# A change to a kernel

A Trainium2 kernel in Tile. Each change is traced through the code before it is run; then its result is given, and at the end why.

## The inputs

From the reference program:

~~~python
D_MODEL = 1024
BATCH = 1
SEQ = 256
DEPTH = 1
HEAD_DIM = 64
N_HEADS_A = 8
DILATED_PATTERNS = ((128, 1), (512, 4), (2048, 16))
N_HEADS_B = 4
DIFF_V_DIM = 2 * HEAD_DIM
WIDTH_A = N_HEADS_A * HEAD_DIM
WIDTH_B = N_HEADS_B * DIFF_V_DIM
N_ALIBI_HEADS = N_HEADS_A + N_HEADS_B
ALIBI_IDX_A = (0, 1, 3, 4, 6, 7, 9, 10)
ALIBI_IDX_B = (2, 5, 8, 11)
IN_SIZES = (WIDTH_A, WIDTH_A, WIDTH_A,
            N_HEADS_B * 2 * HEAD_DIM, N_HEADS_B * 2 * HEAD_DIM, WIDTH_B,
            D_MODEL, D_MODEL)
IN_TOTAL = sum(IN_SIZES)
Q_BLOCK = 128
MASK_VALUE = -1e30
N_EXPERTS = 32
TOP_K = 4
D_EXPERT = D_MODEL
SWIGLU_ALPHA = 1.702
SWIGLU_LIMIT = 7.0
MOE_BLOCK = 256
LN_EPS = 1e-5
SUBLN_EPS = 1e-5
DEEPNORM_ALPHA = (2.0 * DEPTH) ** 0.25
DEEPNORM_BETA = (8.0 * DEPTH) ** -0.25
kernel_name = "hybrid_dilated_diffattn_moe_encoder"
_drawn_inputs = setup_inputs
def setup_inputs(seed: int = 0) -> dict:
    key = jax.random.key(seed)
    ks = jax.random.split(key, 24)
    f32 = jnp.float32
    def nrm(k, shape, scale):
        return jax.random.normal(k, shape, f32) * scale
    col_scale = np.ones((IN_TOTAL,), np.float32)
    offs = np.concatenate([[0], np.cumsum(IN_SIZES)])
    col_scale[offs[2]:offs[3]] = DEEPNORM_BETA
    col_scale[offs[5]:offs[6]] = DEEPNORM_BETA
    return {
        "x": jax.random.normal(ks[0], (BATCH, SEQ, D_MODEL), f32),
        "w_in": nrm(ks[1], (DEPTH, D_MODEL, IN_TOTAL), D_MODEL ** -0.5) * jnp.asarray(col_scale),
        "b_in": nrm(ks[2], (DEPTH, IN_TOTAL), 0.01),
        "lambda_q1": nrm(ks[3], (DEPTH, HEAD_DIM), 0.1),
        "lambda_k1": nrm(ks[4], (DEPTH, HEAD_DIM), 0.1),
        "lambda_q2": nrm(ks[5], (DEPTH, HEAD_DIM), 0.1),
        "lambda_k2": nrm(ks[6], (DEPTH, HEAD_DIM), 0.1),
        "subln_g": 1.0 + nrm(ks[7], (DEPTH, DIFF_V_DIM), 0.02),
        "w_proj_a": nrm(ks[8], (DEPTH, WIDTH_A, D_MODEL), WIDTH_A ** -0.5),
        "w_proj_b": nrm(ks[9], (DEPTH, WIDTH_B, D_MODEL), WIDTH_B ** -0.5),
        "w_out": nrm(ks[10], (DEPTH, D_MODEL, D_MODEL), D_MODEL ** -0.5 * DEEPNORM_BETA),
        "b_out": nrm(ks[11], (DEPTH, D_MODEL), 0.01),
        "ln1_g": 1.0 + nrm(ks[12], (DEPTH, D_MODEL), 0.02),
        "ln1_b": nrm(ks[13], (DEPTH, D_MODEL), 0.02),
        "w_router": nrm(ks[14], (DEPTH, D_MODEL, N_EXPERTS), D_MODEL ** -0.5),
        "b_router": nrm(ks[15], (DEPTH, N_EXPERTS), 0.01),
        "w_up": nrm(ks[16], (DEPTH, N_EXPERTS, D_MODEL, 2 * D_EXPERT), D_MODEL ** -0.5),
        "b_up": nrm(ks[17], (DEPTH, N_EXPERTS, 2 * D_EXPERT), 0.01),
        "w_down": nrm(ks[18], (DEPTH, N_EXPERTS, D_EXPERT, D_MODEL), D_EXPERT ** -0.5 * DEEPNORM_BETA),
        "b_down": nrm(ks[19], (DEPTH, N_EXPERTS, D_MODEL), 0.01),
        "ln2_g": 1.0 + nrm(ks[20], (DEPTH, D_MODEL), 0.02),
        "ln2_b": nrm(ks[21], (DEPTH, D_MODEL), 0.02),
    }
def setup_inputs(seed=0):
    import zlib
    import numpy as np
    out = dict(_drawn_inputs(seed))
    spreads = {}
    factors = {'lambda_q1': 4.454,
     'lambda_k1': 3.542,
     'lambda_q2': 41.794,
     'subln_g': 6.367,
     'b_out': 4.079,
     'b_router': 4.124,
     'b_up': 8.0,
     'b_down': 8.0,
     'ln2_g': 8.695,
     'ln2_b': 8.113}
    for name, (base, spread) in spreads.items():
        noise = np.random.default_rng([zlib.crc32(name.encode()), seed]).standard_normal(out[name].shape)
        drawn = base * np.exp(spread * noise) if base else spread * noise
        out[name] = __import__('jax').numpy.asarray(drawn.astype(out[name].dtype))
    for name, factor in factors.items():
        out[name] = (out[name] * factor).astype(out[name].dtype)
    return out
~~~

## The kernel

This version passes the check below. Parts that the changes do not touch are left out, as marked.

~~~python
import math
from contextlib import ExitStack
import numpy as np
import concourse.bass as bass
import concourse.tile as tile
from concourse import mybir
from concourse._compat import with_exitstack
F32 = mybir.dt.float32
F32R = mybir.dt.float32r
BF16 = mybir.dt.bfloat16
I32 = mybir.dt.int32
AF = mybir.ActivationFunctionType
ALU = mybir.AluOpType
PSUM = bass.MemoryType.PSUM
DRAM = bass.MemoryType.DRAM
P = 128
D = 1024
T = 256
NT = T // P
KD = D // P
NE = 32
TOPK = 4
CAP = 64
HD = 64
FE = 1024
ALPHA = 2.0 ** 0.25
LAM0 = 0.8 - 0.6 * math.exp(0.0)
EPS = 1e-5
LIMIT = 7.0
SWA = 1.702
BIG = 3.0e38
SLOPES = (2.0 ** (-8.0 * np.arange(1, 13) / 12.0)).astype(np.float32)
IDX_A = (0, 1, 3, 4, 6, 7, 9, 10)
IDX_B = (2, 5, 8, 11)
C_ID, C_TRI, C_IO, C_DIST, C_NLC = 0, 128, 256, 384, 896
C_SEL = 1408
C_ALL = 1440
def constants():
    c = np.zeros((P, C_ALL), np.float32)
    p = np.arange(P)
    c[:, C_ID:C_ID + P] = np.eye(P)
    c[:, C_TRI:C_TRI + P] = (p[:, None] < p[None, :])
    c[:, C_IO:C_IO + P] = (p % CAP + 1)[None, :]
    c[:, C_SEL:] = (p[:, None] % NE == np.arange(NE)[None, :])
    t = np.arange(T)
    d = np.abs(t[:, None] - t[None, :])
    n = (d <= 64).astype(int) + (d % 4 == 0) + (d % 16 == 0)
    nlc = np.where(n > 0, -np.log(np.maximum(n, 1)), 1e30)
    for tt in range(NT):
        c[:, C_DIST + tt * T:C_DIST + (tt + 1) * T] = d[tt * P:(tt + 1) * P]
        c[:, C_NLC + tt * T:C_NLC + (tt + 1) * T] = nlc[tt * P:(tt + 1) * P]
    return c
def bcast(ap, n, inner):
    return bass.AP(tensor=ap.tensor, offset=ap.offset, ap=[[0, n], [1, inner]])
@with_exitstack
def encoder(ctx, tc, x, xt, w_mix, b_in, lam, b_out, ln1b, cols, b_r, w_ex, b_up, b_dn,
            cst, out):
    nc = tc.nc
    V, S, G, PE = nc.vector, nc.scalar, nc.gpsimd, nc.tensor
    big = ctx.enter_context(tc.tile_pool(name="big", bufs=1))
    const = ctx.enter_context(tc.tile_pool(name="const", bufs=1))
    small = ctx.enter_context(tc.tile_pool(name="small", bufs=2))
    moe = ctx.enter_context(tc.tile_pool(name="moe", bufs=1))
    SLOTS = ("a0", "qa", "qb", "tab", "v", "pt", "p", "gbc", "oa", "ob", "ga", "bup", "gb", "s0", "s1", "s2", "w0", "w1",
             "x0", "x1")
    def slot(n, dt=F32):
        return big.tile([P, 2048], dt, name=f"r_{n}", tag=f"r_{n}")
    def part(t, lo, n, a):
        return t[:, lo:lo + n].rearrange("p (a b) -> p a b", a=a)
    ident = const.tile([P, P], F32, name="ident")
    io1 = const.tile([P, P], F32, name="io1")
    ones = const.tile([P, P], F32, name="ones")
    V.memset(ones, 1.0)
    epsc = const.tile([P, 1], F32, name="epsc")
    V.memset(epsc, EPS)
    sel = const.tile([P, NE], BF16, name="sel")
    bupp = const.tile([P, 2 * FE], BF16, name="bupp")
    x1 = const.tile([P, NT, D], F32, name="x1")
    posm = const.tile([P, NT, NE], F32, name="posm")
    gat = const.tile([P, NT, NE], F32, name="gat")
    gatT = const.tile([NE + 1, NT, P], F32, name="gatT")
    cnti = const.tile([P, NE + 1], I32, name="cnti")
    here = {}
    stream = [("g", 0), ("u", 0)]
    for e in range(NE):
        stream += [(("g", e + 1), ("d", e), ("u", e + 1)), (("d", e),)][e == NE - 1]
    stream = [(b, e, m) for b, e in stream for m in range(4)]
    def load():
        n = len(here)
        b, e, m = stream[n]
        r = slot(SLOTS[n % len(SLOTS)])
        here[b, e, m] = part(r, 0, 2048, 2)
        c = 1024 if n == len(stream) - 1 else 2048
        for i in range(0, 2048, c):
            nc.sync.dma_start(r[:, i:i + c], w_ex[e, 4 * "gud".index(b) + m, :, i:i + c])
    def weights(b, e):
        while (b, e, 3) not in here:
            load()
        return lambda k: here[b, e, k // 2][:, k % 2]
    with ExitStack() as c1:
        c1.enter_context(tc.manual_schedule())
        psm = c1.enter_context(tc.tile_pool(name="psm", bufs=4, space=PSUM))
        pss = c1.enter_context(tc.tile_pool(name="pss", bufs=1, space=PSUM))
        pst = c1.enter_context(tc.tile_pool(name="pst", bufs=2, space=PSUM))
        xraw = x1.rearrange("p a (c t) -> p (a c) t", t=T)
        xtv = xt.rearrange("(k p) t -> p k t", p=P)
        sl = [slot(n) for n in ("s0", "s1", "s2")]
        slabs = {}
        def load_slab(n, c=2048):
            slabs[n] = sl[n % 3]
            for i in range(0, 2048, c):
                nc.sync.dma_start(slabs[n][:, i:i + c], w_mix[n, :, i:i + c])
        slabs[0] = sl[0]
        for k in range(0, 4, 2):
            nc.sync.dma_start(xraw[:, k:k + 2], xtv[:, k:k + 2])
            nc.sync.dma_start(slabs[0][:, k * 512:(k + 2) * 512], w_mix[0, :, k * 512:(k + 2) * 512])
        nc.sync.dma_start(xraw[:, 4:], xtv[:, 4:])
        bcol = const.tile([P, 73], F32, name="bcol")
        S.dma_start(bcol, cols[:, 0:73])
        load_slab(1)
        v = part(slot("v"), 0, 2048, NT)
        tb = slot("tab")
        dist, nlc, vbc = (part(tb, a, b, NT) for a, b in ((0, 512), (512, 512), (1024, 1024)))
        nc.sync.dma_start(vbc[:, 0], bcast(b_in[1024:1536], P, 512))
        load_slab(2)
        xs2 = [part(slot(n, F32R), 0, 2048, 4) for n in ("x0", "x1")]
        xhl = [xs2[k // 4][:, k % 4] for k in range(KD)]
        nbq = const.tile([P, 41], F32, name="nbq")
        V.tensor_scalar(nbq, bcol[:, :41], -0.125, None, op0=ALU.mult)
        g08 = const.tile([P, 1], F32, name="g08")
        V.tensor_scalar(g08, bcol[:, 40:41], 1.0 - LAM0, None, op0=ALU.mult)
        ws = [slot("w0", F32R), slot("w1", F32R)]
        pieces_in = {}
        def split(n):
            m, i = n // 4, n % 4
            src = slabs[m][:, i * 512:(i + 1) * 512]
            w = ws[n // 2 % 2][:, n % 2 * 1024:n % 2 * 1024 + 1024]
            h, l = w[:, :512], w[:, 512:]
            if m in (2, 3, 8, 9):
                S.activation(h, src, AF.Copy, scale=-0.125)
                V.scalar_tensor_tensor(l, src, -0.125, h.bitcast(F32), op0=ALU.mult, op1=ALU.subtract)
            else:
                S.copy(h, src)
                (G if i == 3 and m or i == 1 and 0 < m < 18 else V).tensor_sub(l, src, h.bitcast(F32))
            pieces_in[n] = w
            if i == 3 and m + 3 < 28:
                load_slab(m + 3)
        hooks = {}
        def at(n, f, *a):
            hooks.setdefault(n, []).append((f, a))
        def next_piece(n):
            for f, a in hooks.pop(n - 1, ()):
                f(*a)
            if n + 3 < 28 * 4:
                split(n + 3)
            return pieces_in.pop(n)
        def products_f(os, n):
            for i in range(4):
                w = next_piece(n + i)
                for j in range(2):
                    for a in range(2):
                        x2 = xhl[2 * i + a]
                        h, l = (w[:, b + a * 256 + j * P:b + a * 256 + (j + 1) * P] for b in (0, 512))
                        if i == 3 and a == 1:
                            PE.matmul(os[j][:, :T], l, x2[:, :T], start=False, stop=False)
                            PE.matmul(os[j], h, x2, start=False, stop=True)
                        else:
                            PE.matmul(os[j], h, x2, start=i == 0 and a == 0, stop=False)
                            PE.matmul(os[j][:, :T], l, x2[:, :T], start=False, stop=False)
        def products_t(os, n, data, ks, last):
            for i, k in enumerate(ks):
                w = next_piece(n + i)
                for tt in range(NT):
                    h, l = data(k, tt)
                    PE.matmul(os[tt], h, w[:, :512], start=k == 0, stop=False)
                    PE.matmul(os[tt], h, w[:, 512:], start=False, stop=False)
                    PE.matmul(os[tt], l, w[:, :512], start=False, stop=k == last)
        def products_q(o, w, i, tt):
            for a in range(2):
                k = 2 * i + a
                (h, l), wh, wl = merged(k, tt), w[:, a * 256:(a + 1) * 256], w[:, 512 + a * 256:512 + (a + 1) * 256]
                PE.matmul(o, h, wh, start=k == 0, stop=False)
                PE.matmul(o, h, wl, start=False, stop=False)
                PE.matmul(o, l, wh, start=False, stop=k == KD - 1)
        def banks():
            return [psm.tile([P, 512], F32, name="pt", tag="mm") for _ in range(2)]
        qk = [part(slot(n), 0, 2048, 8) for n in ("qa", "qb")]
        gates = [part(slot(n), 0, 2048, NT) for n in ("ga", "gb")]
        gbc = slot("gbc")
        def x_of(k, tt):
            return xhl[k][:, tt * P:(tt + 1) * P], xhl[k][:, T + tt * P:T + (tt + 1) * P]
        def unit(n):
            b, c, u = n // 6, n // 2 % 3, n % 2
            pt = banks()
            if n >= 12 or c == 0:
                products_t(pt, 4 * n, x_of, range(KD), KD - 1)
            else:
                products_f(pt, 4 * n)
            for i in range(2):
# ... lines 200 to 205 left out
                elif c == 0:
                    V.tensor_add(v[:, i, b * 512:b * 512 + 512], pt[i], vbc[:, b])
                else:
                    f = 12 * b + 4 * (c - 1) + 2 * u + i
                    o = qk[b][:, 4 * (c - 1) + 2 * u + i]
                    S.activation(o, pt[i][:, :T], AF.Identity, bias=(bcol if c == 2 else nbq)[:, f:f + 1], scale=1.0)
                    V.tensor_add(o, pt[i][:, T:], o)
        rp, rt = slot("p"), slot("pt")
        ps_ = [part(rp, i * 512, 512, NT) for i in range(4)]
        pTs = [part(rt, i * 512, 512, NT) for i in range(2)]
        tabs_ = [part(rt, 1024 + i * 512, 512, NT) for i in range(2)]
        count = {}
        def turn(name, ts):
            count[name] = count.get(name, -1) + 1
            return ts[count[name] % len(ts)]
        oT = [part(slot(n, F32R), 0, 2048, 8) for n in ("oa", "ob")]
        ob = moe.tile([P, 4, T], F32, name="ob", tag="y")
        def table(head, masked):
            t = turn("tab", tabs_)
            if masked:
                S.activation(t, dist, AF.Copy, scale=float(SLOPES[head]))
                G.tensor_add(t, t, nlc)
            else:
                S.activation(t, dist, AF.Copy, scale=float(SLOPES[head]))
            return t
        def softmaxes(b, c, tabs):
            sc = pss.tile([P, 2, NT, T], F32, name="sc")
            for tt in range(NT):
                for j in range(2):
                    js = slice(j * HD, (j + 1) * HD)
                    PE.matmul(sc[:, j, tt], qk[b][js, c, tt * P:(tt + 1) * P], qk[b][js, 4 + c], start=True, stop=True)
            nm = small.tile([P, 4], F32, name="nm")
            z = small.tile([P, 4], F32, name="z")
            ps = []
            for j in range(2):
                p = turn("p", ps_)
                for tt in range(NT):
                    i = 2 * j + tt
                    s = moe.tile([P, T], F32, name="s", tag=("gc", "sg", "at", "y2")[i])
# ... lines 245 to 248 left out
            rz = small.tile([P, 4], F32, name="rz")
# ... lines 250 to 252 left out
        def transposed(p, e):
            tp = pst.tile([P, NT, T], F32, name="pt", tag="tp")
            for st in range(NT):
                for tt in range(NT):
                    PE.transpose(tp[:, st, tt * P:(tt + 1) * P], p[:, tt, st * P:(st + 1) * P], ident)
            t = turn("pT", pTs)
            (S.copy if e is S else V.tensor_copy)(t, tp)
            return t
        def scaled_a(hp):
            ps, rz = held[0, hp]
            for j in range(2):
                V.tensor_scalar(ps[j][:, 0], ps[j][:, 0], rz[:, 2 * j:2 * j + 1], None, op0=ALU.mult)
                S.activation(ps[j][:, 1], ps[j][:, 1], AF.Copy, scale=rz[:, 2 * j + 1:2 * j + 2])
        def turned_a(hp):
            held[0, hp] = [transposed(p, e) for p, e in zip(held[0, hp][0], (S, V))]
        def values_a(hp):
            pts = held.pop((0, hp))
            pv = psm.tile([P, 512], F32, name="pv", tag="mm")[:, :T]
            for st in range(NT):
                for j in range(2):
                    c = (2 * hp + j) * HD
                    PE.matmul(pv[j * HD:(j + 1) * HD], v[:, st, c:c + HD], pts[j][:, st], start=st == 0,
                              stop=st == NT - 1)
            S.copy(oT[0][:, hp], pv)
            V.tensor_sub(oT[0][:, 4 + hp], pv, oT[0][:, hp].bitcast(F32))
        def scaled_b(h):
            (p1, p2), rz = held[1, h]
            nl2 = small.tile([P, 2], F32, name="nl2")
            V.tensor_scalar(nl2, rz[:, 2:4], nlam, None, op0=ALU.mult)
            for tt in range(NT):
                S.activation(p2[:, tt], p2[:, tt], AF.Copy, scale=nl2[:, tt:tt + 1])
                V.scalar_tensor_tensor(p1[:, tt], p1[:, tt], rz[:, tt:tt + 1], p2[:, tt], op0=ALU.mult, op1=ALU.add)
        def turned_b(h):
            held[1, h] = transposed(held[1, h][0][0], S)
        def values_b(h):
            dT = held.pop((1, h))
            pv = psm.tile([P, 512], F32, name="pv", tag="mm")[:, :T]
            c = 512 + h * P
            for st in range(NT):
                PE.matmul(pv, v[:, st, c:c + P], dT[:, st], start=st == 0, stop=st == NT - 1)
            S.copy(ob[:, h], pv)
        def squares_b():
            sq = part(rp, 0, 1024, 4)
            ms = pst.tile([P, 512], F32, name="pt", tag="tp")
            for h in range(4):
                S.activation(sq[:, h], ob[:, h], AF.Square)
                for tt in range(NT):
                    i = 2 * h + tt
                    PE.matmul(ms[:, i:i + 1], sq[:, h, tt * P:(tt + 1) * P], ones[:, 0:1], start=True, stop=True)
            S.activation(rq, ms[:, 0:8], AF.Sqrt, bias=epsc, scale=1.0 / P)
            V.reciprocal(rq, rq)
        def subln_b():
            rb = pss.tile([P, 8, P], F32, name="sc")
            for i in range(8):
                PE.matmul(rb[:, i], rq[:, i:i + 1].to_broadcast([P, P]), ident, start=True, stop=True)
            for h in range(4):
                V.scalar_tensor_tensor(ob[:, h], ob[:, h], g08, rb[:, 2 * h:2 * h + 2].rearrange("p a b -> p (a b)"),
                                       op0=ALU.mult, op1=ALU.mult)
            S.copy(oT[1][:, 0:4], ob)
            V.tensor_sub(oT[1][:, 4:8], ob, oT[1][:, 0:4].bitcast(F32))
        rq = small.tile([P, 8], F32, name="rq")
        lamt = moe.tile([P, 4, HD], F32, name="lamt", tag="oh", bufs=2)
        wr = moe.tile([P, KD, NE], F32, name="wr", tag="ot", bufs=2)
        trif = moe.tile([P, P], F32, name="trif", tag="ot", bufs=2)
        brr = small.tile([1, NE], F32, name="brr")
        def small_loads():
            nc.sync.dma_start(tb[:, 0:1024], cst[:, C_DIST:C_DIST + 1024])
            nc.sync.dma_start(ident, cst[:, C_ID:C_ID + P])
            nc.sync.dma_start(vbc[:, 1], bcast(b_in[2560:3072], P, 512))
            nc.sync.dma_start(lamt.rearrange("p a b -> p (a b)"), bcast(lam, P, 4 * HD))
        def more_loads():
            nc.sync.dma_start(wr.rearrange("p a b -> p (a b)"), cols[:, 73:73 + KD * NE])
            nc.sync.dma_start(brr, b_r[None, :])
            nc.sync.dma_start(trif, cst[:, C_TRI:C_TRI + P])
            nc.sync.dma_start(io1, cst[:, C_IO:C_IO + P])
            nc.sync.dma_start(sums, cst[:, C_SEL:])
        def x_loads():
            for tt in range(NT):
                nc.sync.dma_start(xs[:, tt], x[tt * P:(tt + 1) * P])
            nc.sync.dma_start(bo, bcast(b_out, P, D))
        def gate_rows():
            nc.sync.dma_start(gbc, bcast(b_in[3072:5120], P, 2048))
        def lambdas():
            lp = moe.tile([P, 2, HD], F32, name="lp", tag="og")
            V.tensor_mul(lp, lamt[:, 0:2], lamt[:, 2:4])
            ls = small.tile([P, 2], F32, name="ls")
            V.tensor_reduce(ls, lp, axis=mybir.AxisListType.X, op=ALU.add)
            le = small.tile([P, 2], F32, name="le")
            S.activation(le, ls, AF.Exp)
            V.tensor_sub(nlam, le[:, 1:2], le[:, 0:1])
            V.tensor_scalar(nlam, nlam, -LAM0, None, op0=ALU.add)
# ... lines 344 to 358 left out
        def bias_op():
            if bias_ops:
                bias_ops.pop(0)()
        xs = x1
        bo = moe.tile([P, D], F32, name="bo", tag="xe0")
        def residual_in(tt):
            V.scalar_tensor_tensor(xs[:, tt], xs[:, tt], ALPHA, bo, op0=ALU.mult, op1=ALU.add)
        def gate_sigmoids():
            S.activation(gates[0], gates[0], AF.Sigmoid)
            S.activation(gates[1][:, :, 0:512], gates[1][:, :, 0:512], AF.Sigmoid)
        wrg = const.tile([P, KD, NE], F32, name="wrg")
        sums = const.tile([P, NE], F32, name="sums")
        lgb = const.tile([1, NE], F32, name="lgb")
        csm = const.tile([P, NE], F32, name="csm")
        lgbb = const.tile([P, NE], F32, name="lgbb")
        ones16 = const.tile([P, P], BF16, name="ones16")
        tri16 = const.tile([P, P], BF16, name="tri16")
        def router_parts(i):
# ... lines 377 to 380 left out
            elif i == 1:
                pl = pst.tile([P, 512], F32, name="pt", tag="tp")
# ... lines 383 to 390 left out
            else:
                pl = pst.tile([P, 512], F32, name="pt", tag="tp")
                PE.matmul(pl[:, 64:64 + NE], ones[0:1], lgb, start=True, stop=True)
                V.tensor_copy(lgbb, pl[:, 64:64 + NE])
        nlam = const.tile([P, 1], F32, name="nlam")
        def x_parts(k):
            q, xr = slice(k % 4, k % 4 + 2), xraw[:, k:k + 2]
            S.copy(xs2[k // 4][:, q, :T], xr)
            V.tensor_sub(xs2[k // 4][:, q, T:], xr, xs2[k // 4][:, q, :T].bitcast(F32))
        dummy = small.tile([P, 1], F32, name="dummy")
        tables = {}
        def tables_a(hp):
            tables[0, hp] = [table(IDX_A[2 * hp + j], True) for j in range(2)]
        def table_b(h):
            tables[1, h] = [table(IDX_B[h], False)] * 2
        def scores(b, c):
            softmaxes(b, c, tables.pop((b, c)))
# ... lines 408 to 441 left out
        def merged(k, tt):
            return mh[:, k, tt * P:(tt + 1) * P], ml[:, k, tt * P:(tt + 1) * P]
        def merge(h, br):
            pt = banks()
            products_t(pt, 80 + 8 * h + 4 * br, lambda k, tt: (oT[br][:, k, tt * P:(tt + 1) * P],
                                                              oT[br][:, 4 + k, tt * P:(tt + 1) * P]), range(4), 3)
            for tt in range(NT):
                c = slice(h * 512, (h + 1) * 512)
                g = gates[br][:, tt, c]
                V.tensor_mul(g, pt[tt], g)
                if br:
                    V.tensor_add(g, g, gates[0][:, tt, c])
        def merged_turned(h, tts):
            for tt in tts:
                tp = pst.tile([P, 4, P], F32, name="pt", tag="tp")
                for k in range(4):
                    PE.transpose(tp[:, k], gates[1][:, tt, (4 * h + k) * P:(4 * h + k + 1) * P], ident)
                o = slice(4 * h, 4 * h + 4), slice(tt * P, (tt + 1) * P)
                S.copy(mh[:, o[0], o[1]], tp)
                V.tensor_sub(ml[:, o[0], o[1]], tp, mh[:, o[0], o[1]].bitcast(F32))
# ... lines 462 to 468 left out
        st = const.tile([P, NT, 4, 6], F32, name="st")
        lgq = pss.tile([P, NT, 512], F32, name="lgq", tag="sc")
        lgp = lgq[:, :, P:P + NE]
        lq = const.tile([P, NT, P], F32, name="lq")
        def turned_x(u, tt, xT):
            tp = pst.tile([P, 2, P], F32, name="pt", tag="tp")
            for j in range(2):
                PE.transpose(tp[:, j], xs[:, tt, (2 * u + j) * P:(2 * u + j + 1) * P], ident)
            S.copy(xT[:, tt], tp)
        def logits(u, tt, xT):
            for j in range(2):
                k = 2 * u + j
                g = slice(k % 4 * NE, (k % 4 + 1) * NE)
                if u < 3:
                    PE.matmul(lgq[g, tt, :P], wrg[:, k], xT[:, tt, j], start=k < 4, stop=k >= 2)
                else:
                    PE.matmul(lgp[:, tt], xT[:, tt, j], wrg[:, k], start=False, stop=j == 1)
        def summed(u, tt, py):
            xq = xs[:, tt, u * 256:(u + 1) * 256]
            V.tensor_add(xq, py[tt], xq)
            V.bn_stats(st[:, tt, u], xq)
        mv = small.tile([P, NT, 2], F32, name="mv")
        rs = small.tile([P, NT], F32, name="rs")
        ri = small.tile([P, NT], F32, name="ri")
        nmr = small.tile([P, NT], F32, name="nmr")
        lg = const.tile([P, NT, NE], F32, name="lg")
        top = const.tile([P, NT, 8], F32, name="top")
        nv1 = small.tile([P, NT], F32, name="nv1")
        rep = const.tile([P, NT, NE], F32, name="rep")
        ex = const.tile([P, NT, NE], F32, name="ex")
        s16 = const.tile([P, NT, NE], BF16, name="s16")
        zs = small.tile([P, NT], F32, name="zs")
        V.memset(top, BIG)
        def stats(tt):
            V.bn_aggr(mv[:, tt], st[:, tt].rearrange("p a b -> p (a b)"))
            S.activation(rs[:, tt:tt + 1], mv[:, tt, 1:2], AF.Sqrt, bias=epsc, scale=1.0)
            V.reciprocal(ri[:, tt:tt + 1], rs[:, tt:tt + 1])
        def normed(tt):
            t = slice(tt, tt + 1)
            V.scalar_tensor_tensor(nmr[:, t], mv[:, tt, 0:1], -1.0, ri[:, t], op0=ALU.mult, op1=ALU.mult)
            for q in range(2):
                c = slice(q * 512, (q + 1) * 512)
                S.activation(x1[:, tt, c], xs[:, tt, c], AF.Identity, bias=nmr[:, t], scale=ri[:, t])
        def largest(tt):
            V.scalar_tensor_tensor(lg[:, tt], lgp[:, tt], ri[:, tt:tt + 1], lgbb, op0=ALU.mult, op1=ALU.add)
            t8 = small.tile([P, 8], F32, name="t8")
            V.max(t8, lg[:, tt])
            V.tensor_copy(top[:, tt, :TOPK], t8[:, :TOPK])
            V.match_replace(rep[:, tt], top[:, tt], lg[:, tt], -BIG)
            V.tensor_scalar(s16[:, tt], rep[:, tt], -1e38, None, op0=ALU.is_lt)
        xTs = [moe.tile([P, NT, 2, P], F32, name="xT", tag=t) for t in ("gc", "sg", "at", "y2")]
        def both(f, u):
            for tt in range(NT):
                f(u, tt, xTs[u])
        def logit_sums():
            for tt in range(NT):
                PE.matmul(lgp[:, tt], lq[:, tt], sums, start=True, stop=False)
# ... lines 526 to 529 left out
        py = banks()
# ... lines 531 to 534 left out
        py = banks()
# ... lines 536 to 539 left out
        for tt in range(NT):
            summed(2, tt, [p[:, :256] for p in py])
        py = [p[:, :256] for p in banks()]
        pieces = [next_piece(108 + i) for i in range(4)]
        def quarter(tt, i):
            products_q(py[tt], pieces[i], i, tt)
# ... lines 546 to 550 left out
        for tt in range(NT):
# ... lines 552 to 570 left out
        rk = pst.tile([P, 512], F32, name="pt", tag="tp")
        for tt in range(NT):
# ... lines 573 to 580 left out
    def onehot(pos):
        oh = moe.tile([P, NT, 2, CAP], F32, name="oh", tag="oh", bufs=2)
        sh = [P, NT, 2, CAP]
        V.tensor_tensor(oh, io1[:, :].rearrange("p (a b) -> p a b", a=2)[:, None].to_broadcast(sh),
                        pos[:, :, :, None].to_broadcast(sh), op=ALU.is_equal)
        return oh
    def gather_half(ps, oh, xe, h, tag="m"):
        px = ps.tile([P, 4, P], F32, name="px", tag=tag)
        for k in range(4):
            for tt in range(NT):
                PE.matmul(px[:, k], x1[:, tt, (4 * h + k) * P:(4 * h + k + 1) * P],
                          oh[:, tt].rearrange("p a b -> p (a b)"), start=tt == 0, stop=tt == NT - 1)
        for k in range(4):
            f = 41 + 4 * h + k
            S.activation(xe[:, 4 * h + k], px[:, k], AF.Identity, bias=bcol[:, f + 8:f + 9], scale=bcol[:, f:f + 1])
    def gates_of(ps, oh, i, g):
        sh = [P, NT, 2, CAP]
        og = moe.tile([P, NT, 2, CAP], F32, name="og", tag="og")
        V.tensor_mul(og, oh[:, :, i:i + 1].to_broadcast(sh), g[:, :, None, None].to_broadcast(sh))
        po = ps.tile([P, NT, P], F32, name="po", tag="m")
        for tt in range(NT):
            PE.transpose(po[:, tt], og[:, tt].rearrange("p a b -> p (a b)"), ident)
        ot = moe.tile([P, NT, P], F32, name="ot", tag="ot", bufs=2)
        V.tensor_copy(ot, po)
        return ot
    def up(ps, tag, xe, i, w, bias, o, hooks=()):
        pu = ps.tile([P, 512], F32, name="p" + tag)
        hooks = dict(hooks)
        for h in range(2):
            bias(pu[h * CAP:(h + 1) * CAP], o + h * 512)
        for k in range(KD):
            for h in range(2):
                PE.matmul(pu[h * CAP:(h + 1) * CAP], xe[:, k, i * CAP:(i + 1) * CAP],
                          w(k)[:, h * 512:(h + 1) * 512], start=False, stop=k == KD - 1)
            if k in hooks:
                hooks[k]()
        return pu
    def gate(pg):
        gc = moe.tile([P, 512], F32, name="gc", tag="gc")
        V.tensor_scalar(gc, pg, LIMIT, None, op0=ALU.min)
        sg = moe.tile([P, 512], F32, name="sg", tag="sg")
        S.activation(sg, gc, AF.Sigmoid, scale=SWA)
        V.tensor_mul(sg, sg, gc)
        return sg
    def glu(pu, sg):
        uc = moe.tile([P, 512], F32, name="uc", tag="gc")
        V.tensor_scalar(uc, pu, LIMIT, -LIMIT, op0=ALU.min, op1=ALU.max)
        V.scalar_tensor_tensor(uc, uc, 1.0, sg, op0=ALU.add, op1=ALU.mult)
        return uc
    def turned(ps, a):
        pa = ps.tile([P, 4, P], F32, name="pa", tag="m")
        for j in range(4):
            PE.transpose(pa[:, j], a[:, j * P:(j + 1) * P], ident)
        at = moe.tile([P, 4, P], F32, name="at", tag="at")
        S.copy(at, pa)
        return at
    def down(ps, at, w):
        pd = ps.tile([P, 512], F32, name="pd")
        for k in range(KD):
            for dh in range(2):
                PE.matmul(pd[dh * CAP:(dh + 1) * CAP], at[:, k % 4, k // 4 * CAP:(k // 4 + 1) * CAP],
                          w(k)[:, dh * 512:(dh + 1) * 512], start=k == 0, stop=k == KD - 1)
        y = moe.tile([P, 512], F32, name="y2", tag="y2")
        S.copy(y, pd)
        return y
    def routed(o, tt, dh, ot, y, start, stop):
        q = slice(dh * CAP, (dh + 1) * CAP)
        PE.matmul(o, ot[q, tt], y[q], start=start, stop=stop)
    with ExitStack() as c2:
        acc_ps = c2.enter_context(tc.tile_pool(name="acc_ps", bufs=1, space=PSUM, reuse_waits="tile"))
        ps = c2.enter_context(tc.tile_pool(name="ps", bufs=1, space=PSUM, reuse_waits="tile"))
        acc = [[acc_ps.tile([P, 512], F32, name=f"acc{tt}{dh}") for dh in range(2)] for tt in range(NT)]
        ordered = ExitStack()
        ordered.enter_context(tc.manual_schedule())
        def softmax4():
            for tt in range(NT):
                S.activation(ex[:, tt], lg[:, tt], AF.Exp, bias=nv1[:, tt:tt + 1], scale=1.0)
            V.tensor_mul(ex, ex, s16)
            V.tensor_reduce(zs, ex, axis=mybir.AxisListType.X, op=ALU.add)
            S.activation(dummy, zs[:, 0:1], AF.Sigmoid)
            V.reciprocal(zs, zs)
            V.tensor_mul(gat, ex, zs[:, :, None].to_broadcast([P, NT, NE]))
        def counts():
            ct = ps.tile([P, NE], F32, name="ct", tag="m")
            for tt in range(NT):
                PE.matmul(ct, ones16, s16[:, tt], start=tt == 0, stop=tt == NT - 1)
            cnt = const.tile([P, NE + 1], F32, name="cnt")
            V.tensor_copy(cnt[:, :NE], ct)
            V.tensor_reduce(cnt[:, NE:], cnt[:, :NE], axis=mybir.AxisListType.X, op=ALU.max)
            V.tensor_copy(cnti, cnt)
        bdn = moe.tile([NE + 1, D], F32, name="bdn", tag="y")
        V.memset(gatT[NE:NE + 1], ALPHA)
        def down_biases():
            gt = ps.tile([P, T], F32, name="gt", tag="m")
            for tt in range(NT):
                PE.transpose(gt[:NE, tt * P:(tt + 1) * P], gat[:, tt], ident)
            V.tensor_copy(gatT[:NE], gt[:NE].rearrange("e (a b) -> e a b", a=NT))
            for tt in range(NT):
                for dh in range(2):
                    PE.matmul(acc[tt][dh], gatT[:, tt], bdn[:, dh * 512:(dh + 1) * 512], start=False, stop=False)
        def spread(c, m):
            pr = ps.tile([P, 512], F32, name="pr", tag="m")
            for k in range(4):
                PE.matmul(pr[:, k * P:(k + 1) * P], bcol[:, c + k:c + k + 1].to_broadcast([P, P]), m, start=True, stop=True)
            return pr
        def residual(dh):
            ai = moe.tile([P, P], F32, name="ai", tag="og")
            V.tensor_scalar(ai, ident, ALPHA, None, op0=ALU.mult)
            pr = spread(41 + 4 * dh, ai)
            xg = moe.tile([P, NT, 512], F32, name="xg", tag="y")
            for tt in range(NT):
                V.tensor_mul(xg[:, tt], x1[:, tt, dh * 512:(dh + 1) * 512], pr)
                PE.matmul(acc[tt][dh], ident, xg[:, tt], start=False, stop=False)
        def bias_of(e):
            def bias(o, c):
                PE.matmul(o, sel[:, e:e + 1].to_broadcast([P, CAP]), bupp[:, c:c + 512], start=True, stop=False)
            return bias
        xes, ohs, ots, ys, acts = {}, {}, {}, {}, {}
        def prepare(q):
            ohs[q] = onehot(posm[:, :, 2 * q:2 * q + 2])
            xes[q] = moe.tile([P, KD, P], F32, name="xe", tag=f"xe{q % 2}")
        def gate_of(e, hooks=()):
            acts[e] = gate(up(ps, "g", xes[e // 2], e % 2, weights("g", e), bias_of(e), 0, hooks))
        def up_of(e, hooks=()):
            acts[e] = glu(up(ps, "u", xes[e // 2], e % 2, weights("u", e), bias_of(e), FE, hooks), acts[e])
        def turn_of(e):
            acts[e] = turned(ps, acts[e])
        def down_of(e):
            ys[e] = down(ps, acts.pop(e), weights("d", e))
        def gates_for(e):
            ots[e] = gates_of(ps, ohs[e // 2], e % 2, gat[:, :, e])
        def combine(e):
            ot, y = ots.pop(e), ys.pop(e)
            for tt in range(NT):
                for dh in range(2):
                    routed(acc[tt][dh], tt, dh, ot, y, e == 0, e == NE - 1)
        prepare(0)
        for h in range(2):
            gather_half(ps, ohs[0], xes[0], h, ("m", "pd")[h])
        softmax4()
        S.dma_start(bdn[:NE], b_dn)
        S.dma_start(bdn[NE:], ln1b[None, :])
        gate_of(0, {3: counts})
        up_of(0, {3: lambda: gates_for(0)})
        for e in range(NE):
# ... lines 726 to 728 left out
            def first(n=n, nq=nq):
                prepare(nq)
                gather_half(ps, ohs[nq], xes[nq], 0)
            if n < NE:
                hooks = {5: lambda e=e: turn_of(e)}
                if more:
                    hooks[1] = first
                if n == NE - 1:
                    rows2, fo = part(slot(SLOTS[4]), 0, 2048, 2), part(slot(SLOTS[5]), 0, 2048, 2)
                    def rows(j, dh):
                        S.copy(rows2[:, j, dh * 512:(dh + 1) * 512], spread(57 + 8 * j + 4 * dh, ident))
                    for k, a in zip((1, 2, 3, 4), ((0, 0), (0, 1), (1, 0), (1, 1))):
                        hooks[k] = lambda a=a: rows(*a)
                gate_of(n, hooks)
            else:
                S.activation(dummy, ots[e][:, 0, 0:1], AF.Sqrt, bias=epsc, scale=0.0)
                turn_of(e)
            down_of(e)
            if n < NE:
                hooks = {2: lambda e=e: combine(e), 6: lambda n=n: gates_for(n)}
                if more:
                    hooks[4] = lambda nq=nq: gather_half(ps, ohs[nq], xes[nq], 1)
                up_of(n, hooks)
            if e == 15:
                down_biases()
            if e in (17, 19):
                residual((e - 17) // 2)
            if e == 3:
                most = nc.values_load(cnti[0:1, NE:NE + 1], min_val=0, max_val=T)
        combine(NE - 1)
        def final(h):
            ms = small.tile([P, NT, 2], F32, name="ms2")
            rr = small.tile([P, NT], F32, name="rr2")
            rs = small.tile([P, NT], F32, name="rs2")
            nm = small.tile([P, 1], F32, name="nm2")
            sts = [small.tile([P, 2, 6], F32, name=f"st2{tt}") for tt in range(NT)]
            def stats(tt, i):
                V.bn_stats(sts[tt][:, i], h[tt][i])
            def root(tt):
                V.bn_aggr(ms[:, tt], sts[tt].rearrange("p a b -> p (a b)"))
                S.activation(rr[:, tt:tt + 1], ms[:, tt, 1:2], AF.Sqrt, bias=epsc, scale=1.0)
            def block(tt, i):
                c = slice(i * 512, (i + 1) * 512)
                o, r = fo[:, tt, c], rs[:, tt:tt + 1]
                if (tt, i) == (0, 1):
                    S.activation(o, h[tt][i], AF.Identity, bias=nm, scale=r)
                    G.tensor_mul(o, o, rows2[:, 0, c])
                    G.tensor_add(o, o, rows2[:, 1, c])
                else:
                    V.scalar_tensor_tensor(o, h[tt][i], ms[:, tt, 0:1], rows2[:, 0, c], op0=ALU.subtract, op1=ALU.mult)
                    V.scalar_tensor_tensor(o, o, r, rows2[:, 1, c], op0=ALU.mult, op1=ALU.add)
                ((S if (tt, i) == (0, 1) else nc.sync)).dma_start(out[tt * P:(tt + 1) * P, c], o)
            stats(0, 0)
            stats(0, 1)
            root(0)
            stats(1, 0)
            V.reciprocal(rs[:, 0:1], rr[:, 0:1])
            V.scalar_tensor_tensor(nm, ms[:, 0, 0:1], -1.0, rs[:, 0:1], op0=ALU.mult, op1=ALU.mult)
            stats(1, 1)
            root(1)
            V.reciprocal(rs[:, 1:2], rr[:, 1:2])
            for b in ((0, 0), (1, 0), (1, 1), (0, 1)):
                block(*b)
        final(acc)
        ordered.close()
        with tc.If(most > CAP), ExitStack() as c3:
            dr = c3.enter_context(tc.tile_pool(name="dr", bufs=1, space=DRAM))
            hs = part(slot(SLOTS[0]), 0, 2048, NT)
            for tt in range(NT):
                for i in range(2):
                    V.tensor_copy(hs[:, tt, i * 512:(i + 1) * 512], acc[tt][i])
            pg = part(slot(SLOTS[1]), 0, 2 * NE * NT, NE)
            for tt in range(NT):
                V.tensor_copy(pg[:, :, tt], posm[:, tt])
                V.tensor_copy(pg[:, :, NT + tt], gat[:, tt])
            pgd = dr.tile([P, NE, 2 * NT], F32, name="pgd")
            nc.sync.dma_start(pgd, pg)
            with tc.For_i(0, NE, 1) as e:
                n = nc.values_load(cnti[0:1, bass.ds(e, 1)], min_val=0, max_val=T)
                with tc.If(n > CAP):
                    ws = {}
                    names = iter(SLOTS[2:4] + SLOTS[6:])
                    for m in range(12):
                        r = slot(next(names))
                        ws["gud"[m // 4], m % 4] = part(r, 0, 2048, 2)
                        nc.sync.dma_start(r, w_ex[bass.ds(e, 1), m].rearrange("a p n -> p (a n)"))
                    r2 = slot(next(names))
                    rc = slot(next(names))
                    bt = r2[0:1]
                    nc.sync.dma_start(bt, b_up[bass.ds(e, 1)])
                    pc = rc[:, 0:2 * NT]
                    nc.sync.dma_start(pc, pgd[:, bass.ds(e, 1)].rearrange("p a c -> p (a c)"))
                    def bias(o, c):
                        PE.matmul(o, ones[0:1, :CAP], bt[:, c:c + 512], start=True, stop=False)
                    for m, b0 in enumerate((CAP, 3 * CAP)):
                        with tc.If(n > b0):
                            pos = small.tile([P, NT, 2], F32, name="pos")
                            for i in range(2):
                                V.tensor_scalar(pos[:, :, i], pc[:, :NT], float(-b0 - i * CAP), None, op0=ALU.add)
                            oh = onehot(pos)
                            xe = moe.tile([P, KD, P], F32, name="xe", tag="xe0")
                            for h in range(2):
                                gather_half(ps, oh, xe, h)
                            for i in range(2):
                                w = lambda b: lambda k: ws[b, k // 2][:, k % 2]
                                ot = gates_of(ps, oh, i, pc[:, NT:])
                                sg = gate(up(ps, "g", xe, i, w("g"), bias, 0))
                                a = glu(up(ps, "u", xe, i, w("u"), bias, FE), sg)
                                y = down(ps, turned(ps, a), w("d"))
                                for tt in range(NT):
                                    for dh in range(2):
                                        pc2 = ps.tile([P, 512], F32, name="pc2", tag="m")
                                        routed(pc2, tt, dh, ot, y, True, True)
                                        hv = hs[:, tt, dh * 512:(dh + 1) * 512]
                                        V.tensor_add(hv, hv, pc2)
            final([[hs[:, tt, i * 512:(i + 1) * 512] for i in range(2)] for tt in range(NT)])
_INS = ["x", "xt", "w_mix", "b_in", "lam", "b_out", "ln1_b", "cols",
        "b_router", "w_ex", "b_up", "b_down", "cst"]
def kernel(**inputs):
    import concourse.bacc as bacc
    from concourse.bass_utils import run_bass_kernel_spmd
    a = {k: np.asarray(v)[0] for k, v in inputs.items()}
    a["xt"] = np.ascontiguousarray(a["x"].T)
    a["lam"] = np.concatenate([a["lambda_q1"], a["lambda_q2"], a["lambda_k1"], a["lambda_k2"]])
    rows = np.concatenate([a[k] for k in ("b_in", "subln_g", "ln1_g", "ln1_b", "ln2_g", "ln2_b")]).reshape(-1, P)
    wr = a["w_router"].reshape(KD, P, NE).transpose(1, 0, 2).reshape(P, KD * NE)
    a["cols"] = np.concatenate([rows.T, wr], axis=1)
    a["cst"] = constants()
    def tiles(w, r0, rows, columns):
        w = w[r0:r0 + rows * P].reshape(rows, P, -1, columns).transpose(2, 1, 0, 3)
        return w.reshape(-1, P, 2048)
    def wide(w):
        h = [tiles(w, r, 4, 512) for r in range(0, len(w), 512)]
        return np.stack(h, axis=1).reshape(-1, P, 2048)
    wi = a["w_in"]
    a["w_mix"] = np.concatenate(
        [wide(wi[:, 1024:1536]), tiles(wi[:, :1024], 0, KD, 256), wide(wi[:, 2560:3072]), tiles(wi[:, 1536:2560], 0, KD, 256)]
        + [wide(wi[:, 3072:])]
        + [wide(a[w][:, h * 512:(h + 1) * 512]) for h in range(2) for w in ("w_proj_a", "w_proj_b")]
        + [wide(a["w_out"][:, :512]), tiles(a["w_out"][:, 512:], 0, KD, 256)])
    up = a["w_up"].reshape(NE, 4, 2, P, 2, FE).transpose(0, 4, 1, 3, 2, 5).reshape(NE, 8, P, 2048)
    dn = a["w_down"].reshape(NE, 4, 2, P, D).transpose(0, 1, 3, 2, 4).reshape(NE, 4, P, 2048)
    a["w_ex"] = np.concatenate([up, dn], axis=1)
    nc = bacc.Bacc("TRN2", target_bir_lowering=False, num_devices=1)
    arrays, args = {}, []
    for name in _INS:
        v = np.ascontiguousarray(a[name])
        arrays["in_" + name] = v
        args.append(nc.dram_tensor("in_" + name, v.shape, mybir.dt.from_np(v.dtype), kind="ExternalInput").ap())
    o = nc.dram_tensor("out_0", (T, D), F32, kind="ExternalOutput").ap()
    with tile.TileContext(nc) as tc:
        encoder(tc, *args, o)
    r = run_bass_kernel_spmd(nc, [arrays], core_ids=[0])
    return r.results[0]["out_0"].reshape(1, T, D)
~~~

## The check

Each version is built for the chip and then run in the instruction-level simulator with its race detector on. The run must end, and the outputs must be finite and agree with the reference within bounds. A version can fail by a data race, a semaphore race, a deadlock, NaN or inf, wrong values, a read of memory that it has not written, or a refusal by the build. The simulator fills memory that was never written with NaN and refuses most reads of bytes that still belong to an earlier tile. Tile gives a tile its slot at its first write; tiles of one tag take their slots in the order in which the code first writes them, while other ready work may be reordered; a deadlock over slots is found when the kernel is built.

## Change 1, to the kernel above

~~~diff
--- before.py
+++ after.py
@@ -53,7 +53,7 @@
 def bcast(ap, n, inner):
     return bass.AP(tensor=ap.tensor, offset=ap.offset, ap=[[0, n], [1, inner]])
 @with_exitstack
-def encoder(ctx, tc, x, xt, w_mix, b_in, lam, b_out, ln1b, cols, b_r, w_ex, b_up, b_dn,
+def encoder(ctx, tc, x, xt, w_mix, b_in, lam, b_out, ln1b, ln2g, ln2b, cols, b_r, w_ex, w_last, b_up, b_dn,
             cst, out):
     nc = tc.nc
     V, S, G, PE = nc.vector, nc.scalar, nc.gpsimd, nc.tensor
@@ -91,8 +91,9 @@
         r = slot(SLOTS[n % len(SLOTS)])
         here[b, e, m] = part(r, 0, 2048, 2)
         c = 1024 if n == len(stream) - 1 else 2048
+        src = w_last[m] if (b, e) == ("d", NE - 1) else w_ex[e, 4 * "gud".index(b) + m]
         for i in range(0, 2048, c):
-            nc.sync.dma_start(r[:, i:i + c], w_ex[e, 4 * "gud".index(b) + m, :, i:i + c])
+            nc.sync.dma_start(r[:, i:i + c], src[:, i:i + c])
     def weights(b, e):
         while (b, e, 3) not in here:
             load()
@@ -735,6 +736,9 @@
                     hooks[1] = first
                 if n == NE - 1:
                     rows2, fo = part(slot(SLOTS[4]), 0, 2048, 2), part(slot(SLOTS[5]), 0, 2048, 2)
+                    gb2 = moe.tile([2, 512], F32, name="gb2", tag="y")
+                    for j, r in enumerate((ln2g, ln2b)):
+                        S.dma_start(gb2[j:j + 1], r[None, 0:512])
                     def rows(j, dh):
                         S.copy(rows2[:, j, dh * 512:(dh + 1) * 512], spread(57 + 8 * j + 4 * dh, ident))
                     for k, a in zip((1, 2, 3, 4), ((0, 0), (0, 1), (1, 0), (1, 1))):
@@ -743,7 +747,8 @@
             else:
                 S.activation(dummy, ots[e][:, 0, 0:1], AF.Sqrt, bias=epsc, scale=0.0)
                 turn_of(e)
-            down_of(e)
+            if e < NE - 1:
+                down_of(e)
             if n < NE:
                 hooks = {2: lambda e=e: combine(e), 6: lambda n=n: gates_for(n)}
                 if more:
@@ -755,42 +760,87 @@
                 residual((e - 17) // 2)
             if e == 3:
                 most = nc.values_load(cnti[0:1, NE:NE + 1], min_val=0, max_val=T)
-        combine(NE - 1)
+        at, ot = acts.pop(NE - 1), ots.pop(NE - 1)
+        weights("d", NE - 1)
+        pds = [ps.tile([P, 512], F32, name="pd2", tag=t) for t in ("pd", "pg")]
+        sts = [small.tile([P, 2, 6], F32, name=f"st2{tt}") for tt in range(NT)]
+        hg = moe.tile([P, NT, 512], F32, name="hg", tag="xe0")
+        def last_products(m, ks):
+            for k in ks:
+                w = part(here["d", NE - 1, 2 * m + k // 4].rearrange("p a b -> p (a b)"), 0, 2048, 4)
+                PE.matmul(pds[m][k % 2 * CAP:(k % 2 + 1) * CAP], at[:, k % 4, k // 4 * CAP:(k // 4 + 1) * CAP],
+                          w[:, k % 4], start=k < 2, stop=k >= KD - 2)
+        def last_sums(m):
+            y = moe.tile([P, 512], F32, name="yl", tag=("y2", "gc")[m])
+            S.copy(y[:, :256], pds[m][:, :256])
+            V.tensor_copy(y[:, 256:], pds[m][:, 256:])
+            for tt in range(NT):
+                PE.matmul(acc[tt][m], ot[:, tt], y, start=False, stop=True)
+        def stats(m, tt):
+            V.bn_stats(sts[tt][:, m], acc[tt][m])
+        last_products(0, range(KD))
+        last_products(1, range(2))
+        last_sums(0)
+        for tt in range(NT):
+            stats(0, tt)
+        for tt in range(NT):
+            V.tensor_mul(hg[:, tt], acc[tt][0], rows2[:, 0, :512])
+        last_products(1, range(2, KD))
+        last_sums(1)
+        ms2 = small.tile([P, NT, 2], F32, name="ms2")
+        rr = small.tile([P, NT], F32, name="rr2")
+        rs = small.tile([P, NT], F32, name="rs2")
+        mr = small.tile([P, NT, 2], F32, name="mr2")
+        V.memset(mr, 1.0)
+        mrT = moe.tile([2, NT, P], F32, name="mrT", tag="oh", bufs=2)
+        dg = moe.tile([P, NT, P], F32, name="dg", tag="og")
+        def scales(tt):
+            t = slice(tt, tt + 1)
+            stats(1, tt)
+            V.bn_aggr(ms2[:, tt], sts[tt].rearrange("p a b -> p (a b)"))
+            S.activation(rr[:, t], ms2[:, tt, 1:2], AF.Sqrt, bias=epsc, scale=1.0)
+        def shifts(tt):
+            t = slice(tt, tt + 1)
+            V.reciprocal(rs[:, t], rr[:, t])
+            V.scalar_tensor_tensor(mr[:, tt, 0:1], ms2[:, tt, 0:1], -1.0, rs[:, t], op0=ALU.mult, op1=ALU.mult)
+            S.activation(dg[:, tt], ident, AF.Copy, scale=rs[:, t])
+            tp = ps.tile([2, P], F32, name="tp2", tag="m")
+            PE.transpose(tp, mr[:, tt], ident)
+            pb = ps.tile([P, 512], F32, name="pb", tag=("pu", "pd")[tt])
+            PE.matmul(pb, dg[:, tt], hg[:, tt], start=True, stop=False)
+            S.copy(mrT[:, tt], tp)
+            PE.matmul(pb, mrT[:, tt], gb2, start=False, stop=True)
+            return pb
+        def second(tt):
+            o, h = fo[:, tt, 512:], acc[tt][1]
+            V.scalar_tensor_tensor(o, h, ms2[:, tt, 0:1], rows2[:, 0, 512:], op0=ALU.subtract, op1=ALU.mult)
+            V.scalar_tensor_tensor(o, o, rs[:, tt:tt + 1], rows2[:, 1, 512:], op0=ALU.mult, op1=ALU.add)
+            nc.sync.dma_start(out[tt * P:(tt + 1) * P, 512:], o)
+        scales(0)
+        scales(1)
+        pbs = [shifts(0), shifts(1)]
+        for tt in range(NT):
+            S.copy(fo[:, tt, :512], pbs[tt])
+            S.dma_start(out[tt * P:(tt + 1) * P, :512], fo[:, tt, :512])
+            second(tt)
+        ordered.close()
         def final(h):
+            sts = [small.tile([P, 2, 6], F32, name=f"st2{tt}") for tt in range(NT)]
             ms = small.tile([P, NT, 2], F32, name="ms2")
             rr = small.tile([P, NT], F32, name="rr2")
             rs = small.tile([P, NT], F32, name="rs2")
-            nm = small.tile([P, 1], F32, name="nm2")
-            sts = [small.tile([P, 2, 6], F32, name=f"st2{tt}") for tt in range(NT)]
-            def stats(tt, i):
-                V.bn_stats(sts[tt][:, i], h[tt][i])
-            def root(tt):
+            for tt in range(NT):
+                for i in range(2):
+                    V.bn_stats(sts[tt][:, i], h[tt][i])
                 V.bn_aggr(ms[:, tt], sts[tt].rearrange("p a b -> p (a b)"))
                 S.activation(rr[:, tt:tt + 1], ms[:, tt, 1:2], AF.Sqrt, bias=epsc, scale=1.0)
-            def block(tt, i):
-                c = slice(i * 512, (i + 1) * 512)
-                o, r = fo[:, tt, c], rs[:, tt:tt + 1]
-                if (tt, i) == (0, 1):
-                    S.activation(o, h[tt][i], AF.Identity, bias=nm, scale=r)
-                    G.tensor_mul(o, o, rows2[:, 0, c])
-                    G.tensor_add(o, o, rows2[:, 1, c])
-                else:
+                V.reciprocal(rs[:, tt:tt + 1], rr[:, tt:tt + 1])
+                for i in range(2):
+                    c = slice(i * 512, (i + 1) * 512)
+                    o, r = fo[:, tt, c], rs[:, tt:tt + 1]
                     V.scalar_tensor_tensor(o, h[tt][i], ms[:, tt, 0:1], rows2[:, 0, c], op0=ALU.subtract, op1=ALU.mult)
                     V.scalar_tensor_tensor(o, o, r, rows2[:, 1, c], op0=ALU.mult, op1=ALU.add)
-                ((S if (tt, i) == (0, 1) else nc.sync)).dma_start(out[tt * P:(tt + 1) * P, c], o)
-            stats(0, 0)
-            stats(0, 1)
-            root(0)
-            stats(1, 0)
-            V.reciprocal(rs[:, 0:1], rr[:, 0:1])
-            V.scalar_tensor_tensor(nm, ms[:, 0, 0:1], -1.0, rs[:, 0:1], op0=ALU.mult, op1=ALU.mult)
-            stats(1, 1)
-            root(1)
-            V.reciprocal(rs[:, 1:2], rr[:, 1:2])
-            for b in ((0, 0), (1, 0), (1, 1), (0, 1)):
-                block(*b)
-        final(acc)
-        ordered.close()
+                    nc.sync.dma_start(out[tt * P:(tt + 1) * P, c], o)
         with tc.If(most > CAP), ExitStack() as c3:
             dr = c3.enter_context(tc.tile_pool(name="dr", bufs=1, space=DRAM))
             hs = part(slot(SLOTS[0]), 0, 2048, NT)
@@ -842,8 +892,8 @@
                                         hv = hs[:, tt, dh * 512:(dh + 1) * 512]
                                         V.tensor_add(hv, hv, pc2)
             final([[hs[:, tt, i * 512:(i + 1) * 512] for i in range(2)] for tt in range(NT)])
-_INS = ["x", "xt", "w_mix", "b_in", "lam", "b_out", "ln1_b", "cols",
-        "b_router", "w_ex", "b_up", "b_down", "cst"]
+_INS = ["x", "xt", "w_mix", "b_in", "lam", "b_out", "ln1_b", "ln2_g", "ln2_b",
+        "cols", "b_router", "w_ex", "w_last", "b_up", "b_down", "cst"]
 def kernel(**inputs):
     import concourse.bacc as bacc
     from concourse.bass_utils import run_bass_kernel_spmd
@@ -869,6 +919,7 @@
     up = a["w_up"].reshape(NE, 4, 2, P, 2, FE).transpose(0, 4, 1, 3, 2, 5).reshape(NE, 8, P, 2048)
     dn = a["w_down"].reshape(NE, 4, 2, P, D).transpose(0, 1, 3, 2, 4).reshape(NE, 4, P, 2048)
     a["w_ex"] = np.concatenate([up, dn], axis=1)
+    a["w_last"] = wide(a["w_down"][NE - 1])
     nc = bacc.Bacc("TRN2", target_bir_lowering=False, num_devices=1)
     arrays, args = {}, []
     for name in _INS:
~~~

### Trace

1. Hunks in order.
- Signature and `_INS`: new DRAM inputs `ln2g`, `ln2b`, `w_last`; argument order matches the list.
- `load`: the four ("d", 31) slabs come from `w_last[m]`.
- At n = 31: new tile `gb2` [2, 512], moe tag "y", two ScalarE DMAs.
- `down_of` is skipped for e = 31.
- `combine(31)` and `final(acc)` are replaced: `pds` on PSUM tags "pd", "pg"; `hg` on "xe0"; `yl` on "y2", "gc"; `mrT` on "oh"; `dg` on "og"; `tp2` on "m"; `pb` on "pu", "pd".
- `final` is rewritten and used only inside `tc.If(most > CAP)`.
- Host: `w_last = wide(w_down[31])`.

2. Layout of `w_last`. `wide` calls `tiles(w, r, 4, 512)` for r = 0, 512. Each gives [2 column halves, P, 4, 512]. The stack on axis 1 gives slab index 2·half + rowgroup. `last_products` takes slab `2 * m + k // 4`, piece `k % 4`: rows k·128.., columns of half m. For m = 0, k = 5: slab 1, piece 1, rows 640..767, columns 0..511. Is that the weight that meets `at[:, k % 4, k // 4 * CAP:...]`? For k = 5 the operand is `at[:, 1, 64:128]`, features 512 + 128 = 640 onward. The rows agree.

3. Accumulation in `pds[m]`. Even k writes partitions 0..63, odd k writes 64..127, with `start=k < 2`. k = 0 clears quadrants 0 and 1, k = 1 clears quadrants 2 and 3. The Trainium skill, "PSUM — Partial Sum Buffer", states that groups in different quadrants of one bank are independent, so k = 1 leaves the group of k = 0 intact. `stop=k >= KD - 2` ends them at k = 6, 7. Each half holds a partial sum over four k. In `gates_of`, `og` broadcasts `oh[:, :, i:i + 1]` over both halves, so `ot` rows 0..63 and 64..127 are equal. `PE.matmul(acc[tt][m], ot[:, tt], y, start=False, stop=True)` contracts 128 rows and adds both partial sums. The value equals the old `routed`.

4. PSUM space. Pool `ps` had tags "m", "pd", "pg", "pu" (default tags from `"p" + tag`); `acc_ps` has four banks. All new tiles reuse these tags: 4 + 4 = 8 banks, unchanged. Slot order: `pds[0]` follows the `pd` of expert 30, freed by its copy to `y2`. `pds[1]` follows the `pg` of expert 31, freed by `V.tensor_scalar(gc, pg, ...)`. `pb` of tt = 0 follows `pu` of 31, freed in `glu`. `pb` of tt = 1 follows `pds[0]`, freed by the copies in `last_sums(0)`. `tp2` of tt = 1 waits for `S.copy(mrT[:, 0], tp)`, traced in `shifts(0)`. Every release precedes the next first write in program order, which leaves no cycle.

5. SBUF tags. `gb2` on "y" follows `xg` of `residual(1)` at e = 19, long released. `hg` is 2·512·4 = 4096 bytes, equal to `xe` at 8·128·4. Its predecessor on "xe0" is `xes[14]`, last read by expert 29; expert 31 uses `xes[15]` on "xe1". `yl` for m = 1 on "gc" follows `uc` of 31, last read by `turn_of(31)`. `mrT` (1024 bytes) and `dg` (1024 bytes) fit the slots of `oh` and `og`, whose last readers are in `gates_for(31)`. No tag grows, and all predecessors are done.

6. `last_sums`, the two copies:
`S.copy(y[:, :256], pds[m][:, :256])`
`V.tensor_copy(y[:, 256:], pds[m][:, 256:])`
Two engines read one bank, all four quadrants, disjoint columns. The same PSUM page warns that this pairing collides when the reads overlap, read against read and disjoint columns included. Is anything ordering them? Both touch the single tile `pds[m]`, and Tile serializes any same-bank pair of two engines within a tensor. The code runs under `tc.manual_schedule()`, not `tile_critical`, so Tile still writes the semaphores. The pair is ordered by that rule.

7. Reads of `acc`. `stats(0, tt)` and `V.tensor_mul(hg[:, tt], acc[tt][0], rows2[:, 0, :512])` read `acc[tt][0]` after its last matmul, a tracked read-after-write. Meanwhile TensorE writes `pds[1]`, a different bank, then `acc[tt][1]`, again different banks. Each VectorE op has one PSUM input. `sts[tt][:, 0]` is written in `stats(0, tt)`, `sts[tt][:, 1]` in `scales(tt)`, both before `bn_aggr`. Nothing is read early.

8. Arithmetic of the first half. `pb = dgᵀ·hg` with `dg` = diag(rs) gives rs·h·g. `mr[:, tt]` holds (−mean·rs, 1): column 1 comes from `V.memset(mr, 1.0)`, column 0 from the `scalar_tensor_tensor`. The transpose of [128, 2] gives `tp` [2, 128], copied to `mrT[:, tt]`. `mrT[:, tt]ᵀ·gb2`, with K = 2, adds −mean·rs·g + b. Row 0 of `gb2` is `ln2g[0:512]`, row 1 is `ln2b[0:512]`; both rows are written by DMA before this read. The sum is (h − mean)·rs·g + b, the layer norm. The mean of h is small against its spread, so the fp32 split loses little. `rows2[:, 0]` is `spread(57 + ...)`: columns 41..48 are `ln1_g`, 49..56 `ln1_b`, 57..64 `ln2_g`, so it is g.

9. Row tiles in `pb`. The first matmul has K = 128 and the second K = 2 from partition 0, both into one bank. Could these be different row tiles writing together? Both start at row 0 and share row group 0 of the array. The Trainium skill, "TensorE: Matmul & The Clock Gate", ties concurrency to distinct row groups and states that matmuls start and end in program order. The second, without `start`, finds the bits set by the first and adds.

10. Output. `S.copy(fo[:, tt, :512], pbs[tt])` precedes its DMA; `second(tt)` writes `fo[:, tt, 512:]` from `acc[tt][1]` and stores it. All four blocks of `out` are covered. The removed `final(acc)` took only tracked dependencies with it. The second `acc` half ends with `stop=True` in `last_sums(1)`.

11. The conditional block. `final` allocates `st2`, `ms2`, `rr2`, `rs2` from `small` with two slots, the second use of each tag, so a slot is free. It reads `rows2` and rewrites `fo` and `out` after the earlier stores, tracked on `fo`. Inside, `xe` on "xe0", `og`, `oh`, `pd`, `pu` follow `hg`, `dg`, `mrT`, `pb`, whose readers all lie before the block. Lines 726 to 728, defining `n`, `nq`, `more`, are left out.

12. Weighing. Layout, accumulation flags, slots and arithmetic all close on printed lines. The riskiest new access is the ScalarE and VectorE pair on one bank of `pds[m]` in `last_sums`; it closes because both lines name the same tile, which Tile serializes per bank. If that ordering were missing under the manual schedule, a bank conflict would come first; a build refusal of the 2-partition transpose ranks below it. The forecast is a pass.

Verdict before the run: it passes the check (chance of passing: 72 in 100).

### Result

The version passed the check.

## Why change 1 passed

A near version failed with a data race:

~~~text
PsumBankConflict: PSUM bank conflict (core 0): PE WRITE(acc00_1931) and the earlier PE WRITE(acc00_1931) both use PSUM bank 0, partitions 0-31, and nothing orders them: the earlier instruction is PE instruction #3377 and engine PE is only synchronized with PE instructions through #3372. PSUM collision: two Tensor Engine matmuls from different row tiles (stationary operands at SBUF partitions 0 and 64, tiling mode 64x128) write the same PSUM bank quadrant (partitions 0-127 and 0-127) without ordering. The PE array runs different row tiles of one tiling mode concurrently; on trn2 this is NRT error 1004 (PSUM_COLLISION) at 4 or more fp32 columns per matmul and silently wrong sums at 1-2 columns [cut]
~~~

From that version to this one (the hunks that bear on the fault; 2 others are left out):

~~~diff
--- before.py
+++ after.py
@@ -763,25 +763,25 @@
         at, ot = acts.pop(NE - 1), ots.pop(NE - 1)
         weights("d", NE - 1)
-        pds = [ps.tile([P, 256], F32, name="pd2", tag=t) for t in ("pd", "pg")]
+        pds = [ps.tile([P, 512], F32, name="pd2", tag=t) for t in ("pd", "pg")]
         sts = [small.tile([P, 2, 6], F32, name=f"st2{tt}") for tt in range(NT)]
         hg = moe.tile([P, NT, 512], F32, name="hg", tag="xe0")
-        def last_products(dh, ks):
+        def last_products(m, ks):
             for k in ks:
-                w = part(here["d", NE - 1, 2 * dh + k // 4].rearrange("p a b -> p (a b)"), 0, 2048, 4)
-                for h in range(2):
-                    PE.matmul(pds[dh][h * CAP:(h + 1) * CAP], at[:, k % 4, k // 4 * CAP:(k // 4 + 1) * CAP],
-                              w[:, k % 4, h * 256:(h + 1) * 256], start=k == 0, stop=k == KD - 1)
-        def last_sums(dh):
-            y = moe.tile([P, 256], F32, name="yl", tag=("y2", "gc")[dh])
-            S.copy(y, pds[dh])
-            for tt in range(NT):
-                for h in range(2):
-                    q = slice(h * CAP, (h + 1) * CAP)
-                    PE.matmul(acc[tt][dh][:, h * 256:(h + 1) * 256], ot[q, tt], y[q], start=False, stop=h == 1)
+                w = part(here["d", NE - 1, 2 * m + k // 4].rearrange("p a b -> p (a b)"), 0, 2048, 4)
+                PE.matmul(pds[m][k % 2 * CAP:(k % 2 + 1) * CAP], at[:, k % 4, k // 4 * CAP:(k // 4 + 1) * CAP],
+                          w[:, k % 4], start=k < 2, stop=k >= KD - 2)
+        def last_sums(m):
+            y = moe.tile([P, 512], F32, name="yl", tag=("y2", "gc")[m])
+            S.copy(y[:, :256], pds[m][:, :256])
+            V.tensor_copy(y[:, 256:], pds[m][:, 256:])
+            for tt in range(NT):
+                PE.matmul(acc[tt][m], ot[:, tt], y, start=False, stop=True)
+        def stats(m, tt):
+            V.bn_stats(sts[tt][:, m], acc[tt][m])
         last_products(0, range(KD))
         last_products(1, range(2))
         last_sums(0)
         for tt in range(NT):
-            V.bn_stats(sts[tt][:, 0], acc[tt][0])
+            stats(0, tt)
         for tt in range(NT):
             V.tensor_mul(hg[:, tt], acc[tt][0], rows2[:, 0, :512])
~~~

The easiest place to break was the last expert's write into `acc[tt][m]`. The line that keeps it right is `PE.matmul(acc[tt][m], ot[:, tt], y, start=False, stop=True)`: one matmul per bank, contracting all 128 partitions, so no second row tile exists. It is exact because `last_products` leaves the even and odd k partial sums in the two partition halves of `pds[m]`, and `gates_of` makes both halves of `ot` equal.

The near version looped h over `ot[q, tt]`, `y[q]`, writing `acc[tt][dh][:, h * 256:(h + 1) * 256]`. Its message names two PE writes of `acc00_1931` in bank 0, stationary operands at partitions 0 and 64, tiling mode 64x128; these are the h = 0 and h = 1 matmuls, since `routed` never sends operands at partition 64 to `acc[0][0]`. The rule comes from the message and from the Trainium skill, "PSUM — Partial Sum Buffer": different row tiles of one tiling mode run concurrently and may not write one bank and quadrant unordered. Disjoint columns did not prevent the report. `routed` in `combine` also slices `ot[q, tt]` and still serves the earlier experts; there the slice follows `dh`, so each row tile writes its own bank `acc[tt][dh]`. Behaviour on a chip: not run.

The trace in hindsight. Step 3 decided it: the single 128-row matmul into `acc[tt][m]` adds both partial sums. The trace checked that line for value only and raised the row-tile question at `pb` in step 9, not at `acc`, where the near version failed. Step 12 therefore ranked the copy pair of step 6 as riskiest. The result settles, for the simulator, that this pair draws no report under the manual schedule, that the matmul pair in `pb` draws no report, and that the [2, 128] transpose builds. Step 9 inferred its order from the shared row group; the chip is not run. Steps 4 and 5 rested on `n`, `nq`, `more`, whose lines are left out, as step 11 noted.

To carry over. When a change slices a matmul's operands by partition half, list the PSUM bank and quadrant each slice writes: two row tiles of one tiling mode that nothing orders may not write one bank and quadrant, even at disjoint columns; give them separate banks, or use one matmul over all 128 partitions.
